# A change to a kernel

A Trainium2 kernel in raw Bass. Each change is traced through the code before it is run; then its result is given, and at the end why.

## The inputs

From the reference program:

~~~python
D_MODEL = 1024
BATCH = 1
SEQ = 1024
DEPTH = 1
EPS = 1e-6
NEG_INF = -1e30
A_HEADS = 8
A_HEAD_DIM = 64
A_WIDTH = A_HEADS * A_HEAD_DIM
DILATED_PATTERNS = ((128, 1), (512, 4), (2048, 16))
A_BLOCK = 64
REL_BUCKETS = 32
REL_MAX_DISTANCE = 1024
B_HEADS = 8
B_Q_LORA = 256
B_KV_LORA = 128
B_QK_NOPE = 64
B_QK_ROPE = 32
B_V_DIM = 64
B_WIDTH = B_HEADS * B_V_DIM
ROPE_THETA = 10000.0
B_Q_BLOCK = 128
MIX_WIDTH = A_WIDTH + B_WIDTH
IN_PROJ_WIDTH = 3 * A_WIDTH + B_Q_LORA + B_KV_LORA + B_QK_ROPE
N_GROUPS = 4
EXPERTS_PER_GROUP = 8
N_EXPERTS = N_GROUPS * EXPERTS_PER_GROUP
TOP_K_IN_GROUP = 2
EXPERT_FF = 256
MOE_BLOCK = 128
DEPTH_2 = 2
N_EVEN = (DEPTH_2 + 1) // 2
N_ODD = DEPTH_2 // 2
RET_HEADS = 4
RET_DK = 64
RET_DV = 128
RET_CHUNK = 128
ROPE_BASE = 10000.0
SB_HEADS = 8
SB_DH = 64
SB_BLOCK = 128
HG_HEADS = 4
HG_DK = 128
HG_DV = 128
HG_CHUNK = 16
LRU_WIDTH = 512
LRU_BLOCKS = 8
LRU_BW = LRU_WIDTH // LRU_BLOCKS
CONV_W = 4
LRU_C = 8.0
RET_QK = RET_HEADS * RET_DK
def setup_inputs(seed=0):
    out = dict(first_inputs(seed))
    for name, value in second_inputs(seed + 1).items():
        if name != "x":
            out[name + "_2"] = value
    return out
def setup_inputs(seed=0):
    import zlib
    import numpy as np
    out = dict(_drawn_inputs(seed))
    spreads = {}
    factors = {'b_router_group': 4.819,
     'b_router_expert': 5.334,
     'conv_b_2': 3.436,
     'lru_b_a_2': 61.721,
     'lru_b_x_2': 33.888,
     'post_norm_w_2': 2.67}
    for name, (base, spread) in spreads.items():
        noise = np.random.default_rng([zlib.crc32(name.encode()), seed]).standard_normal(out[name].shape)
        drawn = base * np.exp(spread * noise) if base else spread * noise
        out[name] = __import__('jax').numpy.asarray(drawn.astype(out[name].dtype))
    for name, factor in factors.items():
        out[name] = (out[name] * factor).astype(out[name].dtype)
    return out
~~~

## The kernel

This version passes the check below. Parts that the changes do not touch are left out, as marked.

~~~python
import math
from contextlib import ExitStack, contextmanager
import numpy as np
import concourse.bass as bass
from concourse import mybir
F32 = mybir.dt.float32
F32R = mybir.dt.float32r
U32 = mybir.dt.uint32
ALU = mybir.AluOpType
ACT = mybir.ActivationFunctionType
AX = mybir.AxisListType
P = 128
D = 1024
S = 1024
NT = S // P
BANK = 512
EPS = 1e-6
NEG = -1e30
class Stage:
    def __init__(self, nc):
        self.nc, self.ctx, self.sems = nc, ExitStack(), []
    def sb(self, name, shape, dt=F32):
        return self.ctx.enter_context(self.nc.sbuf_tensor(name, shape, dt))
    def ps(self, name, shape, dt=F32):
        return self.ctx.enter_context(self.nc.psum_tensor(name, shape, dt))
    def sem(self, name):
        s = self.nc.alloc_semaphore(name)
        self.sems.append(s)
        return s
@contextmanager
def stage(nc):
    st = Stage(nc)
# ... lines 33 to 42 left out
def product(pe, out, n, a, b, before=None):
# ... lines 44 to 49 left out
def project(nc, name, hT, nk, chunks, gain=None):
# ... lines 51 to 63 left out
    with stage(nc) as st:
# ... lines 65 to 72 left out
        hi_ok, lo_ok = st.sem(name + "_hi_ok"), st.sem(name + "_lo_ok")
# ... lines 74 to 76 left out
        with nc.Block() as block:
# ... lines 78 to 113 left out
            def split_hi(act, g):
# ... lines 115 to 117 left out
                if g >= 2:
                    last = groups(chunks[g - 2]) - 1
                    act.wait_ge(mm_done[last], uses[g - 2][last] + 1)
                for k in range(ks[g][1]):
                    if not loads[g]:
                        act.wait_ge(k_in[k], 16)
                    act.activation(w[:, g % 2, HI, k, 0:n], raw[:, g % 2, k, 0:n], ACT.Copy,
                                   scale=1.0 if gain is None else gcol[:, ks[g][0] + k:ks[g][0] + k + 1]).then_inc(hi_ok, 1)
# ... lines 126 to 182 left out
    def __init__(self, nc, st, name, ident, width, loads, groups, hT=None, y_psum=None, post=None,
                 gate=None, expert_rows=None, keep=None, keep_normed=None, ns=2):
        self.ident, self.width, self.loads, self.groups, self.hT, self.ns = ident, width, loads, groups, hT, ns
# ... lines 186 to 190 left out
        sb = lambda n, shape=(P, ns, width), dt=F32: st.sb(name + n, list(shape), dt)
# ... lines 192 to 202 left out
        self.half = sb("_half", (P, 1))
# ... lines 204 to 206 left out
        sem = lambda n: st.sem(name + n)
# ... lines 208 to 212 left out
        self.sq, self.ms_ok, self.rs_ok, self.z_ok, self.sig, self.silu, self.zg_ok = (
            sem(n) for n in ("_sq", "_ms_ok", "_rs_ok", "_z_ok", "_sig", "_silu", "_zg_ok"))
        self.turned, self.hi_ok, self.lo_ok = sem("_turned"), sem("_hi_ok"), sem("_lo_ok")
# ... lines 216 to 407 left out
def norm_rows(nc, name, ident, width, loads, groups, also=None, **options):
# ... lines 409 to 447 left out
def mix_out(nc, name, ident, hT, w_out, gain, front, back, nr=4):
    with stage(nc) as st:
# ... lines 450 to 453 left out
        gain_in, hi_ok, lo_ok, y_done, y_free = (st.sem(name + n) for n in ("_gain_in", "_whi_ok", "_wlo_ok", "_y_done", "_y_free"))
# ... lines 455 to 459 left out
        with nc.Block() as block:
# ... lines 461 to 485 left out
            def scale(k):
# ... lines 487 to 537 left out
        self.ps = st.ps("bt_ps", [P, self.W])
        self.consts_in, self.mm, self.added, self.scaled, self.stored = (
            st.sem("bt_" + n) for n in ("in", "mm", "added", "scaled", "stored"))
# ... lines 541 to 563 left out
    for T in range(peel):
# ... lines 565 to 568 left out
    for T in range(total - TURN + peel, total + lag):
# ... lines 570 to 572 left out
def reached(eng, sem, n):
    if not isinstance(n, int) or n > 0:
        eng.wait_ge(sem, n)
def softmax_attention(nc, name, ident, heads, scale, q_src, k_src, v_src, out, table=None, rope=None):
    DV, T8 = 64, NT
# ... lines 578 to 583 left out
    with stage(nc) as st:
        qraw, kraw = (st.sb(name + n, [P, 2, S]) for n in ("_qraw", "_kraw"))
        qs, kh, kl = (st.sb(name + n, [P, 2, S], F32R) for n in ("_qs", "_kh", "_kl"))
# ... lines 587 to 596 left out
        sps = [st.ps(f"{name}_s{s}", [P, S]) for s in range(2)]
# ... lines 598 to 601 left out
        kr_in, kr_ok, hi_ok, lo_ok, s_done, s_free, max_done, nm_done, p_done = (
            st.sem(name + n) for n in ("_kr_in", "_kr_ok", "_hi_ok", "_lo_ok", "_s_done", "_s_free", "_max", "_nm_done", "_p_done"))
        turned_a, turned_b, pT_a, pT_b = (st.sem(name + n) for n in ("_turned_a", "_turned_b", "_pT_a", "_pT_b"))
# ... lines 605 to 607 left out
        with nc.Block() as block:
# ... lines 609 to 651 left out
            def _(pool):
                def split_lo(u, done, hi):
                    def lo(dst, raw, n, total):
# ... lines 655 to 671 left out
            def _(pe):
                if rope:
                    pe.wait_ge(kr_ok, 3)
                def body(l, T):
                    if active(T, 0, total):
# ... lines 677 to 681 left out
                        for c in range(2):
                            cc = slice(c * BANK, (c + 1) * BANK)
# ... lines 684 to 713 left out
            def _(dve):
                def body(l, T):
                    if active(T, 0, total):
                        u, i = l // T8, l % T8
                        dve.wait_ge(s_done, T + 1)
                        if table is not None:
# ... lines 720 to 723 left out
                            dve.tensor_tensor_reduce(out=sc[:, l % 2, :], in0=sps[l % 2][:, :], in1=wb[:, u, i * P:i * P + S][:, ::-1],
                                                     scale=1.0, scalar=-3e38, op0=ALU.add, op1=ALU.max,
# ... lines 726 to 747 left out
                def lo(dst, raw):
# ... lines 749 to 834 left out
def first_attention(nc, A, C, scr, ident, hT):
# ... lines 836 to 849 left out
    qk = scr["qkT"]
# ... lines 851 to 894 left out
def constants():
    rel = (S - 1) - np.arange(2 * S)
    half, exact = 16, 8
# ... lines 898 to 920 left out
    scale = 64 ** -0.5
# ... lines 922 to 935 left out
NG, NE, FF = 4, 32, 256
# ... lines 937 to 939 left out
def route(nc, ident, hT, A, C, tok_of_slot, slot_out, gates, slots, over, weights):
    with stage(nc) as st:
# ... lines 942 to 948 left out
        ones = st.sb("ro_ones", [P, P])
# ... lines 950 to 956 left out
        kk = st.sb("ro_kk", [P, 8, NT, NE])
# ... lines 958 to 968 left out
        pr = st.ps("ro_pr", [P, BANK])
# ... lines 970 to 1136 left out
def experts(nc, ident, xn, A, tok_of_slot, slot_out, weights):
    out_v = slot_out.rearrange("(p b) n -> p b n", b=NB)
    wgu, wd, w_in = weights.wgu, weights.wd, weights.w_in
    with stage(nc) as st:
# ... lines 1141 to 1154 left out
        consts_in, idx_in = st.sem("ex_consts"), st.sem("ex_idx_in")
# ... lines 1156 to 1158 left out
        turned, xT_ok, gu_ok, sig_ok, hh_ok, h2_ok, hturned, hT_ok, dn_ok, ob_a, ob_b = (
# ... lines 1160 to 1284 left out
def further_blocks(nc, ident, xn, A, tok_of_slot, slot_out, over):
# ... lines 1286 to 1289 left out
    with stage(nc) as st:
# ... lines 1291 to 1302 left out
        consts_in, w_in, idx_ok, x_in, turned, xT_ok, gu_ok, sig_ok, hh_ok, h2_ok, hturned, hT_ok, dn_ok, ob_ok, stored = (
# ... lines 1304 to 1398 left out
SCRATCH.update(x1=(S, D), xn=(S, D), slot_out=(P * NB, D), x2=(S, D))
RH, RDV = 4, 128
def retention(nc, ident, rows_in, C, out):
# ... lines 1402 to 1404 left out
    with stage(nc) as st:
# ... lines 1406 to 1418 left out
        sps = [st.ps(f"re_s{i}", [P, BANK]) for i in range(2)]
        ops = [st.ps(f"re_o{i}", [P, BANK]) for i in range(2)]
        kv = st.ps("re_kv", [P, BANK])
        consts_in, m1, rotated, decayed, turned, T_ok, s_ok, sc_ok, o_ok, kv_ok, state_ok, ob_ok = (
# ... lines 1423 to 1426 left out
        with nc.Block() as block:
# ... lines 1428 to 1458 left out
            def _(pe):
                for s in range(NT + 1):
# ... lines 1461 to 1473 left out
                    if s >= 1:
# ... lines 1475 to 1479 left out
                        for h in range(RH):
                            p0, j = 64 * (h % 2), h // 2
                            mm = pe.matmul(kv[p0:p0 + 64, j * RDV:(j + 1) * RDV], dec[:, t % 4, RH + h, :], v[:, h, :],
                                           start=True, stop=True, skip_group_check=True)
                        mm.then_inc(kv_ok, 1)
                        pe.wait_ge(sc_ok, 2 * (t + 1))
                        pe.wait_ge(state_ok, 2 * t + 1)
                        if t >= 1:
                            pe.wait_ge(ob_ok, 2 * t)
# ... lines 1489 to 1493 left out
                        mm.then_inc(o_ok, 1)
                    if s < NT:
# ... lines 1496 to 1499 left out
                        for h in range(RH):
                            p0, j = 64 * (h % 2), h // 2
                            mm = pe.matmul(sps[h % 2][:, j * P:(j + 1) * P], qkT[p0:p0 + 64, u, 2 + j, :], qkT[p0:p0 + 64, u, j, :],
                                           start=True, stop=True)
                        mm.then_inc(s_ok, 1)
            @block.vector
            def _(dve):
                def decay(t):
                    dve.wait_ge(rotated, 2 * (t + 1))
                    if t >= 4:
                        dve.wait_ge(turned, t - 3)
                        dve.wait_ge(kv_ok, t - 3)
                    dve.tensor_tensor(dec[:, t % 4, :, :], rot[:, t % 4, :, :], rowdec[:, :].unsqueeze(2).to_broadcast([P, QK, 64]),
                                      ALU.mult).then_inc(decayed, 1)
                dve.memset(state[:, 0, :, :], 0.0).then_inc(state_ok, 1)
                dve.wait_ge(consts_in, 64)
                decay(0)
                for s in range(NT + 1):
                    if s < NT:
                        u = s % 2
                        dve.wait_ge(turned, s + 1)
                        if s >= 2:
                            dve.wait_ge(o_ok, s - 1)
# ... lines 1523 to 1526 left out
                    if s >= 1:
                        t = s - 1
                        u = t % 2
                        dve.wait_ge(kv_ok, t + 1)
                        dve.wait_ge(state_ok, 2 * t + 1)
                        if t >= 1:
                            dve.wait_ge(o_ok, t)
                        for j in range(2):
                            dve.scalar_tensor_tensor(out=state[:, 1 - u, j, :], in0=state[:, u, j, :], scalar=gch[:, j:j + 1],
                                                     in1=kv[:, j * RDV:(j + 1) * RDV], op0=ALU.mult, op1=ALU.add).then_inc(state_ok, 1)
                    if s < NT:
                        u = s % 2
                        dve.wait_ge(s_ok, s + 1)
                        for q in range(2):
                            dve.tensor_tensor(by_parity(sc[:, u, :], q), sps[q][:, 0:2 * P].rearrange("p (j n) -> p j n", j=2),
                                              by_parity(dmat[:, :], q), ALU.mult).then_inc(sc_ok, 1)
            @block.scalar
            def _(act):
                for t in range(NT):
                    u = t % 2
                    act.wait_ge(o_ok, t + 1)
                    if t >= 2:
                        act.wait_ge(stored[u], 16 * (t // 2))
                    for q in range(2):
                        act.activation(by_parity(ob[:, u, :], q), ops[q][:, 0:2 * P].rearrange("p (j n) -> p j n", j=2),
                                       ACT.Copy).then_inc(ob_ok, 1)
                    act.wait_ge(ob_ok, 2 * (t + 1))
                    act.dma_start(rows(out, t), ob[:, u, :]).then_inc(stored[u], 16)
                act.wait_ge(stored[0], 64)
                act.wait_ge(stored[1], 64)
def stick_breaking(nc, ident, heads, qkT_in, v_in_d, C, out):
    T8, DV = NT, 64
    total = heads * T8
    widths = [(i + 1) * P for i in range(T8)]
    with stage(nc) as st:
# ... lines 1562 to 1574 stand in the diff
        ops = [st.ps(f"sb_op{s}", [P, BANK]) for s in range(2)]
# ... lines 1576 to 1584 stand in the diff
            return min(i + 1, BANK // P), i + 1
        with nc.Block() as block:
            @block.sync
            def _(sp):
                def load_raw(h, u):
                    for b in range(2):
                        sp.dma_start(qraw[64 * b:64 * b + 64, u, :], qkT_in[bass.ds(h * 64, 64), :]).then_inc(raw_in[u], 16)
                        sp.dma_start(kraw[64 * b:64 * b + 64, u, :], qkT_in[bass.ds(h * 64 + 512, 64), :]).then_inc(raw_in[u], 16)
                def load_v(h, u):
                    sp.dma_start(v[:, u, :, :], v_in_d[:, bass.ds(h * 64, 64)].rearrange("(t p) d -> p t d", p=P)).then_inc(v_in[u], 16)
                def store(h, u):
                    sp.wait_ge(o_done, h * T8 + T8)
# ... lines 1597 to 1602 left out
                sp.dma_start(masks[:, :, :], C["strict"]).then_inc(consts_in, 16)
# ... lines 1604 to 1606 left out
                with sp.Fori(0, heads // 2 - 1) as r:
                    for u in range(2):
                        h = r * 2 + u
                        sp.wait_ge(lo_ok, h * 8 + 8)
                        sp.sem_inc(passed, 1)
                        load_raw(h + 2, u)
                        store(h, u)
                        sp.wait_ge(pv_done, h * T8 + T8)
                        sp.sem_inc(passed, 1)
                        load_v(h + 2, u)
                for u in range(2):
                    store(heads - 2 + u, u)
                for u in range(2):
# ... lines 1620 to 1635 stand in the diff
                        a, b = halves(m % T8)
                        reached(pe, w_ok, T - 2)
                        reached(pe, wT_a, T - 3)
                        reached(pe, wT_b, T - 3)
                        for k in range(b):
                            mm = pe.transpose(tps[:, k * P:(k + 1) * P], w[:, m % 4, k * P:(k + 1) * P], ident[:, :])
                            if k == a - 1 and b > a:
                                mm.then_inc(turned_a, 1)
                        if b > a:
                            mm.then_inc(turned_b, 1)
                        else:
                            mm.then_inc(turned_a, 1)
                            pe.wait_ge(turned_a, T - 2)
                            pe.sem_inc(turned_b, 1)
                    if active(T, 4, total):
                        m = (l - 4) % TURN
                        u, i = m // T8, m % T8
                        if i == 0:
                            pe.wait_ge(v_in[u], T - 4 - 8 * u + 16)
                        reached(pe, o_done, T - 5)
                        reached(pe, wT_a, T - 3)
                        reached(pe, wT_b, T - 3)
# ... lines 1658 to 1662 left out
            @block.scalar
            def _(act):
                def split_hi(u, n_in):
                    act.wait_ge(raw_in[u], n_in)
                    act.activation(qs[:, u, :], qraw[:, u, :], ACT.Copy).then_inc(hi_ok, 4)
                    act.activation(kh[:, u, :], kraw[:, u, :], ACT.Copy).then_inc(hi_ok, 4)
                split_hi(0, 64)
                def body(l, T):
# ... lines 1671 to 1678 stand in the diff
                        reached(act, turned_b, T - 2)
                        if b > a:
                            reached(act, pv_done, T - 4)
                            act.activation(wT[:, m % 2, a * P:b * P], tps[:, a * P:b * P], ACT.Copy).then_inc(wT_b, 1)
# ... lines 1683 to 1691 stand in the diff
                tiles(act, total, 8, 4, body)
            @block.vector
            def _(dve):
                def split_lo(u, n_hi):
                    dve.wait_ge(hi_ok, n_hi)
                    dve.tensor_tensor(qs[64:P, u, :], qraw[64:P, u, :], qs[64:P, u, :].bitcast(F32), ALU.subtract).then_inc(lo_ok, 4)
# ... lines 1698 to 1706 stand in the diff
                        a, _ = halves(m % T8)
                        reached(dve, turned_a, T - 2)
                        reached(dve, pv_done, T - 4)
                        dve.tensor_copy(wT[:, m % 2, 0:a * P], tps[:, 0:a * P]).then_inc(wT_a, 1)
# ... lines 1711 to 1721 stand in the diff
                    if active(T, 4, total):
                        m = (l - 4) % TURN
                        u, i = m // T8, m % T8
                        reached(dve, pv_done, T - 3)
                        if i == 0:
                            dve.wait_ge(stored[u], T - 4 - 8 * u + 16)
                        dve.tensor_copy(o[:, u, i, :], ops[m % 2][:, 0:DV]).then_inc(o_done, 1)
# ... lines 1729 to 1742 stand in the diff
                                           ALU.mult).then_inc(w_ok, 1)
                tiles(pool, total, 8, 0, body)
HH = 4
LEVELS = [64, 32, 16, 8, 4, 2, 1]
def hgrn2(nc, ident, fT_in, v_in, C, out):
    NL = len(LEVELS)
    HB = P // 2
    UC = NT // 2
    U = UC * P
    NU = HH * 2
    NG_ = HH * NT
    LEVELS_OF = ((0,), (1, 2), (3, 4), (5, 6))
    with stage(nc) as st:
        q = st.sb("hg_q", [P, 2, S])
        f = st.sb("hg_f", [P, 2, S])
# ... lines 1758 to 1764 stand in the diff
        mask = st.sb("hg_mask", [P, NL, HB])
        ms = st.sb("hg_ms", [P, 2, NL, HB])
        sT = st.sb("hg_sT", [P, 2, HB])
        cross = st.sb("hg_cross", [P, 2, HB])
        vt, vb = st.sb("hg_vt", [P, 2, NT, P]), st.sb("hg_vb", [P, 2, NT, P])
# ... lines 1770 to 1784 stand in the diff
        def of_unit(buf, n):
            return buf[:, (n // 2) % 2, (n % 2) * U:(n % 2 + 1) * U]
        def chunk(G):
            return G // UC, G // NT, G % NT, slice(G % UC * P, (G % UC + 1) * P)
        def schedule(step, prep):
            for part in range(4):
                prep(0, part)
            prep(1, 0)
            for G in range(NG_ + 1):
                step(G)
                n, part = (G + 1) // UC + 1, (G + 1) % UC
                if G + 1 >= 1 and n < NU:
                    prep(n, part)
        with nc.Block() as block:
            @block.sync
            def _(sp):
# ... lines 1801 to 1806 left out
                def load_qv(h):
                    u = h % 2
                    if h >= 2:
                        sp.wait_ge(o_ok, NT * (h - 1))
                        sp.wait_ge(kv_ok, NT * (h - 1))
                        sp.wait_ge(qb_ok, 2 * (h - 1))
# ... lines 1813 to 1815 left out
                    sp.dma_start(vt[0:HB, u, :, :], vr[0:HB]).then_inc(qv_in[u], 16)
                    sp.dma_start(vb[HB:P, u, :, :], vr[HB:P]).then_inc(qv_in[u], 16)
                load_f(0)
                load_qv(0)
                sp.dma_start(mask[:, :, :], C["levels"]).then_inc(consts_in, 16)
                load_f(1)
                load_qv(1)
                for h in range(HH):
# ... lines 1824 to 1826 left out
                    sp.wait_ge(ob_ok, NT * (h + 1))
# ... lines 1828 to 1831 left out
            def _(act):
                def logs(h, part):
                    fh = f[:, h % 2, :]
                    if part == 0:
                        act.wait_ge(f_in[h % 2], 16 * (h // 2 + 1))
                        if h >= 2:
                            act.wait_ge(s_ok, NT * (h - 1))
                            act.wait_ge(qk_ok, 4 * NL * (h - 1))
                            act.wait_ge(kb_ok, 2 * (h - 1))
                        k_of = kk[:, 2 * h % 4:2 * h % 4 + 2, :].rearrange("p a n -> p (a n)")
                        act.activation(k_of, fh, ACT.Sigmoid, scale=-1.0).then_inc(k_ok, 1)
                    elif part == 1:
                        if h >= 1:
                            act.wait_ge(ln_ok, h)
                        act.activation(az[:, :], fh, ACT.Abs).then_inc(az_ok, 1)
                        act.wait_ge(az_ok, h + 1)
                        act.activation(ez[:, :], az[:, :], ACT.Exp, scale=-1.0).then_inc(ez_ok, 1)
                    else:
                        act.wait_ge(ez_ok, h + 1)
                        if h >= 1:
# ... lines 1852 to 1857 stand in the diff
                        if g >= 2:
                            act.wait_ge(qk_ok, 2 * (g - 1))
                        act.activation(ex[:, g % 2, :], df[:, g % 2, :], ACT.Exp).then_inc(ex_ok, 1)
                    if part == 3:
                        act.wait_ge(b_ok, UC * (n + 1))
                        if n >= 2:
                            act.wait_ge(state_ok, UC * (n - 1))
                            act.wait_ge(qb_ok, n - 1)
                        act.activation(eb[:, n % 2, :], b[:, :], ACT.Exp).then_inc(eb_ok, 1)
                        act.wait_ge(dl_ok, n + 1)
                        if n >= 1:
                            act.wait_ge(kb_ok, n)
                        act.activation(el[:, :], dl[:, :], ACT.Exp).then_inc(el_ok, 1)
                def step(G):
                    if G < NG_:
# ... lines 1873 to 1879 stand in the diff
                        act.activation(kr[:, G % 2, :], tps[:, 0:P], ACT.Copy).then_inc(kr_ok, 1)
                    if G >= 1:
                        _, h, c, _ = chunk(G - 1)
                        if c == 0 and h >= 2:
                            act.wait_ge(stored[h % 2], 16 * (h // 2))
                        act.wait_ge(o_ok, G)
                        act.activation(ob[:, h % 2, c, :], ops[:, 0:P], ACT.Copy).then_inc(ob_ok, 1)
                    if G % NT < 3 and G // NT + 1 < HH:
                        logs(G // NT + 1, G % NT)
                for part in range(3):
                    logs(0, part)
                schedule(step, prep)
            @block.gpsimd
            def _(pool):
                def prep(n, part):
                    if part == 0:
                        pool.wait_ge(qv_in[n // 2 % 2], 64 * (n // 4 + 1))
                        pool.wait_ge(k_ok, n // 2 + 1)
                        if n >= 2:
                            pool.wait_ge(s_ok, UC * (n - 1))
                    for l in LEVELS_OF[part]:
                        g, m = n * NL + l, LEVELS[l]
                        pool.wait_ge(ex_ok, g + 1)
                        for half, src in enumerate((kk[:, n % 4, :], of_unit(q, n))):
                            pool.tensor_tensor(split(qk[:, n % 2, l, :], m)[:, :, half, :], split(src, m)[:, :, half, :],
                                               split(ex[:, g % 2, :], m)[:, :, half, :], ALU.mult).then_inc(qk_ok, 1)
                    if part == 3:
                        if n >= 2:
                            pool.wait_ge(o_ok, UC * (n - 1))
                            pool.wait_ge(turned, UC * (n - 1))
                        pool.wait_ge(eb_ok, n + 1)
                        pool.tensor_tensor(qb[:, n % 2, :], of_unit(q, n), eb[:, n % 2, :], ALU.mult).then_inc(qb_ok, 1)
                        pool.wait_ge(el_ok, n + 1)
                        pool.tensor_tensor(kb[:, n % 2, :], kk[:, n % 4, :], el[:, :], ALU.mult).then_inc(kb_ok, 1)
                pool.memset(vt[HB:P, :, :, :], 0.0).then_inc(halves_ok, 1)
                pool.wait_ge(halves_ok, 1)
                pool.memset(vb[0:HB, :, :, :], 0.0).then_inc(halves_ok, 1)
                pool.wait_ge(halves_ok, 2)
                pool.memset(cross[HB:P, :, :], 0.0).then_inc(halves_ok, 1)
                pool.wait_ge(halves_ok, 3)
                schedule(lambda G: None, prep)
            @block.vector
            def _(dve):
                dve.memset(ones[:, :], 1.0).then_inc(ones_ok, 1)
                dve.wait_ge(ones_ok, 1)
                def prep(n, part):
                    if part == 0:
                        dve.wait_ge(ln_ok, n // 2 + 1)
                        dve.scalar_tensor_tensor(out=lf[:, :], in0=of_unit(f, n), scalar=0.0,
                                                 in1=ln[:, n % 2 * U:(n % 2 + 1) * U], op0=ALU.min,
                                                 op1=ALU.subtract).then_inc(lf_ok, 1)
                        dve.wait_ge(lf_ok, n + 1)
                        if n >= 1:
                            dve.wait_ge(eb_ok, n)
                        for c in range(UC):
# ... lines 1935 to 1953 stand in the diff
                        dve.wait_ge(consts_in, 16)
                    if G < NG_:
                        dve.wait_ge(s_ok, G + 1)
                        dve.tensor_tensor(ms[:, G % 2, :, :].rearrange("p l n -> p (l n)"), sps[G % 2][:, 0:NL * HB],
                                          mask[:, :, :].rearrange("p l n -> p (l n)"), ALU.mult).then_inc(ms_ok, 1)
                        dve.wait_ge(ms_ok, G + 1)
                        if G >= 2:
                            dve.wait_ge(o_ok, G - 1)
                        dve.reduce_sum(sT[:, G % 2, :], ms[:, G % 2, :, :].rearrange("p l n -> p n l"), AX.X).then_inc(sT_ok, 1)
                    if G >= 1:
                        n, h, c, cc = chunk(G - 1)
                        dve.wait_ge(kv_ok, G)
                        if c == 0:
                            dve.wait_ge(state0, h + 1)
                        if G >= 2:
                            dve.wait_ge(state_ok, G - 1)
                            dve.wait_ge(o_ok, G - 1)
                        dve.wait_ge(eb_ok, n + 1)
                        dve.scalar_tensor_tensor(out=state[:, (c + 1) % 2, :], in0=state[:, c % 2, :],
                                                 scalar=eb[:, n % 2, cc.stop - 1:cc.stop], in1=kvs[:, 0:P],
                                                 op0=ALU.mult, op1=ALU.add).then_inc(state_ok, 1)
                    if G % NT == 0 and G < NG_:
                        if G:
                            dve.wait_ge(state_ok, G)
                        dve.memset(state[:, 0, :], 0.0).then_inc(state0, 1)
                schedule(step, prep)
            @block.tensor
            def _(pe):
                for G in range(NG_ + 1):
                    if G < NG_:
                        n, h, c, cc = chunk(G)
                        if G % UC == 0:
                            pe.wait_ge(qk_ok, 2 * NL * (n + 1))
                            pe.wait_ge(kb_ok, n + 1)
                            pe.wait_ge(qb_ok, n + 1)
                        if G >= 2:
# ... lines 1990 to 1996 stand in the diff
                                          start=True, stop=True, skip_group_check=True)
                        for b0, half in ((0, lo), (HB, hi)):
                            mm = pe.matmul(sps[G % 2][b0:b0 + HB, (NL - 1) * HB:NL * HB], kk[:, n % 4, half],
                                           q[:, h % 2, c * P + b0:c * P + b0 + HB], start=True, stop=True, skip_group_check=True)
                        mm.then_inc(s_ok, 1)
                        if G >= 1:
                            pe.wait_ge(kr_ok, G)
                        pe.transpose(tps[:, 0:P], kb[:, n % 2, cc], ident[:, :]).then_inc(turned, 1)
                    if G >= 1:
                        n, h, c, cc = chunk(G - 1)
                        pe.wait_ge(kr_ok, G)
                        if G >= 2:
                            pe.wait_ge(state_ok, G - 1)
                        pe.matmul(kvs[:, 0:P], kr[:, (G - 1) % 2, :], vv[:, h % 2, c, :], start=True, stop=True).then_inc(kv_ok, 1)
                        if c == 0:
                            pe.wait_ge(state0, h + 1)
                        if G >= 2:
                            pe.wait_ge(ob_ok, G - 1)
                        pe.matmul(ops[:, 0:P], qb[:, n % 2, cc], state[:, c % 2, :], start=True, stop=False, skip_group_check=True)
                        pe.wait_ge(sT_ok, G)
                        pe.wait_ge(cross_ok, G)
                        if G == 1:
                            pe.wait_ge(halves_ok, 3)
                        u = (G - 1) % 2
                        pe.matmul(ops[0:HB, 0:P], sT[:, u, :], vt[:, h % 2, c, :], start=False, stop=True, skip_group_check=True)
                        pe.matmul(ops[HB:P, 0:P], sT[:, u, :], vb[:, h % 2, c, :], start=False, stop=False, skip_group_check=True)
                        pe.matmul(ops[HB:P, 0:P], cross[:, u, :], vv[:, h % 2, c, :], start=False, stop=True,
                                  skip_group_check=True).then_inc(o_ok, 1)
def rg_lru(nc, xT_in, A, hT):
    NTI = 4
    with stage(nc) as st:
# ... lines 2028 to 2037 left out
        pa, px = st.ps("lr_pa", [P, S]), st.ps("lr_px", [P, S])
        consts_in, cleared, e_ok, d, conv, mm, r_ok, ig_ok, u1_ok, c8_ok, a_ok, th_ok, m2_ok, mu_ok, sg_ok, gs_ok, pads = (
            st.sem("lr_" + n) for n in ("consts", "cleared", "e_ok", "step", "conv", "mm", "r_ok", "ig_ok", "u1_ok", "c8_ok", "a_ok",
                                        "th_ok", "m2_ok", "mu_ok", "sg_ok", "gs_ok", "pads"))
        wab_in, hg_ok, hi_ok, lo_ok = (st.sem("lr_" + n) for n in ("wab_in", "hg_ok", "hi_ok", "lo_ok"))
        x_in = [st.sem(f"lr_x_in{u}") for u in range(2)]
        g_in = [st.sem(f"lr_g_in{u}") for u in range(2)]
        with nc.Block() as block:
            @block.sync
            def _(sp):
# ... lines 2048 to 2056 left out
                for j in range(4):
                    sp.dma_start(cw[:, :, j], A["conv_w_2"][0, j, :].rearrange("(t p) -> p t", p=P), **slow).then_inc(consts_in, 16)
                for dst, name in ((cb, "conv_b_2"), (ba, "lru_b_a_2"), (bx, "lru_b_x_2"), (lam, "lru_lambda_2")):
                    sp.dma_start(dst[:, :], A[name][0].rearrange("(t p) -> p t", p=P), **slow).then_inc(consts_in, 16)
# ... lines 2061 to 2068 left out
            def _(pool):
# ... lines 2070 to 2074 left out
                for t in range(NTI):
                    pool.wait_ge(hi_ok, t + 1)
                    pool.tensor_tensor(hT[:, LO, 4 + t, :], hg[:, t % 2, :], hT[:, HI, 4 + t, :].bitcast(F32),
                                       ALU.subtract).then_inc(lo_ok, 1)
# ... lines 2079 to 2204 left out
SCRATCH.update(erows=(S, 1536), sqkT=(1024, S), srows=(S, 1024), ret=(S, 512), stick=(S, 512), x3=(S, D),
               oT=(2048, S), orows=(S, 1024), hc=(S, 512))
def build(nc, A, C, out):
    scr = {n: nc.dram_tensor("scr_" + n, s, F32, kind="Internal").ap() for n, s in SCRATCH.items()}
    with ExitStack() as ctx:
        ident = ctx.enter_context(nc.sbuf_tensor("ident", [P, P], F32))
# ... lines 2211 to 2233 left out
~~~

## The check

Each version is built for the chip and then run in the instruction-level simulator with its race detector on. The run must end, and the outputs must be finite and agree with the reference within bounds. A version can fail by a data race, a semaphore race, a deadlock, NaN or inf, wrong values, a read of memory that it has not written, or a refusal by the build. The simulator fills memory that was never written with NaN and refuses most reads of bytes that still belong to an earlier tile.

## Change 1, to the kernel above

~~~diff
--- before.py
+++ after.py
@@ -1562,13 +1562,14 @@
         qraw, kraw = (st.sb("sb_" + n, [P, 2, S]) for n in ("qraw", "kraw"))
         qs, kh, kl = (st.sb("sb_" + n, [P, 2, S], F32R) for n in ("qs", "kh", "kl"))
         v = st.sb("sb_v", [P, 2, NT, DV])
-        om = st.sb("sb_om", [P, 2, S])
         be = st.sb("sb_be", [P, 4, S])
         pr = st.sb("sb_pr", [P, 2, S + 1])
         w = st.sb("sb_w", [P, 4, S])
         wT = st.sb("sb_wT", [P, 2, S])
         ones = st.sb("sb_ones", [P, S])
         masks = st.sb("sb_masks", [P, 2, P])
+        far = st.sb("sb_far", [P, P], F32R)
+        eye = st.sb("sb_eye", [P, P], F32R)
         o = st.sb("sb_ob", [P, 2, NT, DV])
         sps = [st.ps(f"sb_s{s}", [P, S]) for s in range(2)]
         tps = st.ps("sb_t", [P, S])
@@ -1576,9 +1577,9 @@
         raw_in = [st.sem(f"sb_raw_in{s}") for s in range(2)]
         v_in = [st.sem(f"sb_v_in{s}") for s in range(2)]
         stored = [st.sem(f"sb_stored{s}") for s in range(2)]
-        (consts_in, ones_ok, hi_ok, lo_ok, z_ok, om_ok, be_ok, om_masked, be_masked, pr_ok, w_ok, turned_a, turned_b,
+        (consts_in, ones_ok, far_ok, hi_ok, lo_ok, z_ok, om_ok, be_ok, pr_ok, w_ok, turned_a, turned_b,
          wT_a, wT_b, pv_done, o_done) = (
-            st.sem("sb_" + n) for n in ("consts", "ones_ok", "hi_ok", "lo_ok", "z_ok", "om_ok", "be_ok", "om_masked", "be_masked",
+            st.sem("sb_" + n) for n in ("consts", "ones_ok", "far_ok", "hi_ok", "lo_ok", "z_ok", "om_ok", "be_ok",
                                         "pr_ok", "w_ok", "turned_a", "turned_b", "wT_a", "wT_b", "pv_done", "o_done"))
         passed = st.sem("sb_passed")
         def halves(i):
@@ -1620,16 +1621,20 @@
                     sp.wait_ge(stored[u], 16 * (heads // 2 + 1))
             @block.tensor
             def _(pe):
+                pe.wait_ge(far_ok, 2)
                 def body(l, T):
                     if active(T, 0, total):
                         u, i = l // T8, l % T8
                         if i == 0:
                             pe.wait_ge(lo_ok, T + 8)
-                        reached(pe, be_ok, T - 1)
+                        reached(pe, pr_ok, T - 1)
                         for c0 in range(0, widths[i], BANK):
                             cc = slice(c0, min(widths[i], c0 + BANK))
+                            last = cc.stop == widths[i]
                             pe.matmul(sps[l % 2][:, cc], qs[:, u, i * P:(i + 1) * P], kh[:, u, cc], start=True, stop=False)
-                            mm = pe.matmul(sps[l % 2][:, cc], qs[:, u, i * P:(i + 1) * P], kl[:, u, cc], start=False, stop=True)
+                            mm = pe.matmul(sps[l % 2][:, cc], qs[:, u, i * P:(i + 1) * P], kl[:, u, cc], start=False, stop=not last)
+                            if last:
+                                mm = pe.matmul(sps[l % 2][:, i * P:(i + 1) * P], eye[:, :], far[:, :], start=False, stop=True)
                         mm.then_inc(z_ok, 1)
                     if active(T, 3, total):
                         m = (l - 3) % TURN
@@ -1671,8 +1676,10 @@
                     if active(T, 0, total):
                         n = widths[l % T8]
                         act.wait_ge(z_ok, T + 1)
-                        reached(act, pr_ok, T - 1)
-                        act.activation(om[:, l % 2, 0:n], sps[l % 2][:, 0:n], ACT.Sigmoid, scale=-0.125).then_inc(om_ok, 1)
+                        reached(act, w_ok, T - 3)
+                        act.activation(be[:, l % 4, 0:n], sps[l % 2][:, 0:n], ACT.Sigmoid, scale=0.125).then_inc(be_ok, 1)
+                        act.wait_ge(be_ok, T + 1)
+                        act.activation(sps[l % 2][:, 0:n], sps[l % 2][:, 0:n], ACT.Sigmoid, scale=-0.125).then_inc(om_ok, 1)
                     if active(T, 3, total):
                         m = (l - 3) % TURN
                         a, b = halves(m % T8)
@@ -1683,9 +1690,6 @@
                         else:
                             act.sem_inc(wT_b, 1)
                     if active(T, 0, total):
-                        n = widths[l % T8]
-                        reached(act, w_ok, T - 3)
-                        act.activation(be[:, l % 4, 0:n], sps[l % 2][:, 0:n], ACT.Sigmoid, scale=0.125).then_inc(be_ok, 1)
                         if l % T8 == 3 and active(T + 5, 0, total):
                             u = 1 - l // T8
                             split_hi(u, (T + 5 - 8 * u) * 4 + 64)
@@ -1698,9 +1702,11 @@
                     dve.tensor_tensor(kl[:, u, :], kraw[:, u, :], kh[:, u, :].bitcast(F32), ALU.subtract).then_inc(lo_ok, 4)
                 dve.memset(ones[:, :], 1.0).then_inc(ones_ok, 1)
                 dve.memset(pr[:, :, S:S + 1], 1.0).then_inc(ones_ok, 1)
+                dve.tensor_copy(eye[:, :], ident[:, :]).then_inc(far_ok, 1)
+                dve.wait_ge(consts_in, 16)
+                dve.tensor_scalar(far[:, :], masks[:, 1, :], NEG, None, ALU.mult).then_inc(far_ok, 1)
                 split_lo(0, 8)
                 dve.wait_ge(ones_ok, 2)
-                dve.wait_ge(consts_in, 16)
                 def body(l, T):
                     if active(T, 3, total):
                         m = (l - 3) % TURN
@@ -1711,11 +1717,8 @@
                     if active(T, 0, total):
                         n = widths[l % T8]
                         dve.wait_ge(om_ok, T + 1)
-                        d = om[:, l % 2, n - P:n]
-                        dve.tensor_tensor(d, d, masks[:, 1, :], ALU.max).then_inc(om_masked, 1)
-                        dve.wait_ge(om_masked, T + 1)
                         reached(dve, w_ok, T - 1)
-                        dve.tensor_tensor_scan(pr[:, l % 2, S - n:S][:, ::-1], om[:, l % 2, 0:n][:, ::-1], ones[:, 0:n], 1.0,
+                        dve.tensor_tensor_scan(pr[:, l % 2, S - n:S][:, ::-1], sps[l % 2][:, 0:n][:, ::-1], ones[:, 0:n], 1.0,
                                                ALU.mult, ALU.mult).then_inc(pr_ok, 1)
                         if l % T8 == 4 and active(T + 4, 0, total):
                             split_lo(1 - l // T8, T + 4 + 8)
@@ -1729,14 +1732,10 @@
                 tiles(dve, total, 8, 4, body)
             @block.gpsimd
             def _(pool):
-                pool.wait_ge(consts_in, 16)
                 def body(l, T):
                     if active(T, 0, total):
                         n = widths[l % T8]
                         pool.wait_ge(be_ok, T + 1)
-                        d = be[:, l % 4, n - P:n]
-                        pool.tensor_tensor(d, d, masks[:, 0, :], ALU.mult).then_inc(be_masked, 1)
-                        pool.wait_ge(be_masked, T + 1)
                         pool.wait_ge(pr_ok, T + 1)
                         reached(pool, turned_b, T - 3)
                         pool.tensor_tensor(w[:, l % 4, 0:n], be[:, l % 4, 0:n], pr[:, l % 2, S - n + 1:S + 1],
@@ -1758,7 +1757,7 @@
         vv = st.sb("hg_v", [P, 2, NT, P])
         kk = st.sb("hg_k", [P, 4, U])
         az, ez, ln = (st.sb("hg_" + n, [P, S]) for n in ("az", "ez", "ln"))
-        lf, b, dl, el = (st.sb("hg_" + n, [P, U]) for n in ("lf", "b", "dl", "el"))
+        b, dl, el = (st.sb("hg_" + n, [P, U]) for n in ("b", "dl", "el"))
         df, ex, eb, qb, kb = (st.sb("hg_" + n, [P, 2, U]) for n in ("df", "ex", "eb", "qb", "kb"))
         qk = st.sb("hg_qk", [P, 2, NL, U])
         ones = st.sb("hg_ones", [P, P])
@@ -1770,15 +1769,16 @@
         kr = st.sb("hg_kr", [P, 2, P])
         state = st.sb("hg_state", [P, 2, P])
         ob = st.sb("hg_ob", [P, 2, NT, P])
-        sps = [st.ps(f"hg_s{i}", [P, 2 * BANK]) for i in range(2)]
+        sps = [st.ps(f"hg_s{i}", [P, BANK]) for i in range(2)]
         tps, ops, kvs = st.ps("hg_t", [P, BANK]), st.ps("hg_o", [P, BANK]), st.ps("hg_kv", [P, BANK])
+        lf, bm = st.ps("hg_lf", [P, U]), st.ps("hg_bm", [P, U])
         f_in = [st.sem(f"hg_f_in{u}") for u in range(2)]
         qv_in = [st.sem(f"hg_qv_in{u}") for u in range(2)]
         stored = [st.sem(f"hg_stored{u}") for u in range(2)]
         (consts_in, ones_ok, k_ok, az_ok, ez_ok, ln_ok, lf_ok, b_ok, df_ok, ex_ok, qk_ok, dl_ok, eb_ok, el_ok, qb_ok, kb_ok,
-         s_ok, ms_ok, sT_ok, cross_ok, halves_ok, turned, kr_ok, o_ok, kv_ok, state_ok, ob_ok, state0) = (
+         s_ok, ms_ok, sT_ok, cross_ok, halves_ok, bm_ok, turned, kr_ok, o_ok, kv_ok, state_ok, ob_ok, state0) = (
             st.sem("hg_" + n) for n in ("consts", "ones_ok", "k_ok", "az_ok", "ez_ok", "ln_ok", "lf_ok", "b_ok", "df_ok", "ex_ok",
-                                        "qk_ok", "dl_ok", "eb_ok", "el_ok", "qb_ok", "kb_ok", "s_ok", "ms_ok", "sT_ok", "cross_ok", "halves_ok", "turned",
+                                        "qk_ok", "dl_ok", "eb_ok", "el_ok", "qb_ok", "kb_ok", "s_ok", "ms_ok", "sT_ok", "cross_ok", "halves_ok", "bm_ok", "turned",
                                         "kr_ok", "o_ok", "kv_ok", "state_ok", "ob_ok", "state0"))
         def split(x, m):
             return x.rearrange("p (n h m) -> p n h m", h=2, m=m)
@@ -1852,6 +1852,11 @@
                             act.wait_ge(lf_ok, 2 * h)
                         act.activation(ln[:, :], ez[:, :], ACT.Ln, bias=1.0).then_inc(ln_ok, 1)
                 def prep(n, part):
+                    if part == 0:
+                        act.wait_ge(b_ok, UC * (n + 1))
+                        if n >= 1:
+                            act.wait_ge(dl_ok, n)
+                        act.activation(bm[:, :], b[:, :], ACT.Copy).then_inc(bm_ok, 1)
                     for l in LEVELS_OF[part]:
                         g = n * NL + l
                         act.wait_ge(df_ok, 2 * (g + 1))
@@ -1873,7 +1878,7 @@
                         act.wait_ge(s_ok, G + 1)
                         if G >= 2:
                             act.wait_ge(o_ok, G - 1)
-                        act.activation(cross[0:HB, G % 2, :], sps[G % 2][0:HB, BANK:BANK + HB], ACT.Copy).then_inc(cross_ok, 1)
+                        act.activation(cross[0:HB, G % 2, :], sps[G % 2][0:HB, NL * HB:], ACT.Copy).then_inc(cross_ok, 1)
                         act.wait_ge(turned, G + 1)
                         if G >= 2:
                             act.wait_ge(kv_ok, G - 1)
@@ -1935,19 +1940,21 @@
                             cc = slice(c * P, (c + 1) * P)
                             dve.tensor_tensor_scan(b[:, cc], ones[:, :], lf[:, cc], 0.0, ALU.mult, ALU.add).then_inc(b_ok, 1)
                         dve.wait_ge(b_ok, UC * (n + 1))
+                        dve.wait_ge(bm_ok, n + 1)
                     for l in LEVELS_OF[part]:
                         g, m = n * NL + l, LEVELS[l]
                         if g >= 2:
                             dve.wait_ge(ex_ok, g - 1)
                         bv, dv = split(b[:, :], m), split(df[:, g % 2, :], m)
-                        mid = bv[:, :, 0, m - 1:m].to_broadcast([P, U // (2 * m), m])
+                        mid = split(bm[:, :], m)[:, :, 0, m - 1:m].to_broadcast([P, U // (2 * m), m])
                         dve.tensor_tensor(dv[:, :, 0, :], mid, bv[:, :, 0, :], ALU.subtract).then_inc(df_ok, 1)
                         dve.tensor_tensor(dv[:, :, 1, :], bv[:, :, 1, :], mid, ALU.subtract).then_inc(df_ok, 1)
                     if part == 3:
                         bc = b[:, :].rearrange("p (n m) -> p n m", m=P)
+                        last = bm[:, :].rearrange("p (n m) -> p n m", m=P)[:, :, P - 1:P].to_broadcast([P, UC, P])
                         if n >= 1:
                             dve.wait_ge(el_ok, n)
-                        dve.tensor_tensor(dl[:, :].rearrange("p (n m) -> p n m", m=P), bc[:, :, P - 1:P].to_broadcast([P, UC, P]), bc,
+                        dve.tensor_tensor(dl[:, :].rearrange("p (n m) -> p n m", m=P), last, bc,
                                           ALU.subtract).then_inc(dl_ok, 1)
                 def step(G):
                     if G == 0:
@@ -1990,7 +1997,7 @@
                             pe.wait_ge(ms_ok, G - 1)
                             pe.wait_ge(cross_ok, G - 1)
                         lo, hi = slice(cc.start, cc.start + HB), slice(cc.start + HB, cc.stop)
-                        pe.matmul(sps[G % 2][0:HB, BANK:BANK + HB], qk[:, n % 2, 0, lo], qk[:, n % 2, 0, hi], start=True, stop=True)
+                        pe.matmul(sps[G % 2][0:HB, NL * HB:], qk[:, n % 2, 0, lo], qk[:, n % 2, 0, hi], start=True, stop=True)
                         for l in range(1, NL):
                             for b0, half in ((0, lo), (HB, hi)):
                                 pe.matmul(sps[G % 2][b0:b0 + HB, (l - 1) * HB:l * HB], qk[:, n % 2, l, half], qk[:, n % 2, l, half],
~~~

### Trace

1. Hunks in order.
 - Stick buffers: `om` goes; `far` and `eye`, both [P,P] F32R, arrive.
 - Stick semaphores: `om_masked` and `be_masked` go; `far_ok` arrives.
 - Stick PE: `far_ok` wait; `sps` reuse now gated on `pr_ok`; a third matmul adds `far` to the diagonal block.
 - Stick ACT: `be` first, then sigmoid in place in `sps`.
 - Stick DVE: makes `eye` and `far`; the scan reads `sps`.
 - Stick Pool: masking goes.
 - hgrn2: `lf` moves to PSUM; new PSUM `bm`, semaphore `bm_ok`; `sps` shrinks from two banks to one each; the cross block moves to columns `NL * HB:`.
 - hgrn2 ACT copies `b` to `bm`; DVE reads `bm` for `mid` and `last`.

2. Space. Stick PSUM: `sps` 2x2 banks, `tps` 2, `ops` 2, total 8, unchanged. SBUF loses 8 KiB per partition (`om`) and gains 1 KiB. hgrn2: U = 4*128 = 512 fp32, one bank. `sps` 2, `tps`, `ops`, `kvs` 3, `lf`, `bm` 2, total 7 of 8. SBUF loses `lf`. Space closes.

3. Are `eye` and `far` ready for the first matmul? DVE does `tensor_copy(eye...)` and `tensor_scalar(far...)`, each +1 on `far_ok`, the second after `consts_in` 16. `pe.wait_ge(far_ok, 2)` comes before the body and needs both. DVE reaches these lines without waiting on PE, so no cycle. `ident` is also the operand of the existing transposes; its fill is in left-out lines.

4. Does the mask matmul hit the right columns? i=0: width 128, one chunk 0:128, last, block 0:128. i=3: chunk 0:512, block 384:512. i=4: chunks 0:512 and 512:640, only the second last, block 512:640. i=7: last chunk 512:1024, block 896:1024. It is always in the bank whose bits the preceding start set, so `start=False` accumulates. The stopping matmul names fewer columns than the starting one, but the same bank and all quadrants; on the chip `last_mm` has no effect per the Trainium skill (PSUM), and how a group check counts it is not printed. `z_ok` is attached to this last matmul.

5. Values. eye.T @ far = far, either -1e30 or -0. Where the mask is 1, `be` = sigmoid(-1.25e29) = 0, and `om` = sigmoid(+1.25e29) = 1, which is what `max` with 1 gave. Where it is 0, z is unchanged. Products 0 * -1e30 are finite zeros. `masks[:, 0]` was a multiplier on `be`; from its name and use it is the complement of plane 1, though the constant's lines are left out. No NaN appears.

6. `sps` slot order in stick. ACT reads z into `be`, waits `be_ok` T+1, then overwrites in place with `om_ok`. DVE scans after `om_ok` T+1. PE at tile T waits `pr_ok` T-1, the scan of tile T-2, the last user of the slot. T=2 needs 1; T=10 needs 9. The removed `pr_ok` wait on ACT is carried by `z_ok`. The scan has one PSUM input (`sps`) and one SBUF input (`ones`), within VectorE's limit of one PSUM tensor.

7. `be` and `pr` slots. ACT's `be[l%4]` waits `w_ok` T-3, tile T-4's product. Pool reads `be` after `be_ok` T+1 and `pr` after `pr_ok` T+1. DVE keeps `w_ok` T-1 before reusing `pr`. Pool no longer reads `masks`, so its dropped `consts_in` wait is unneeded.

8. Can the earlier `w_ok` wait on ACT deadlock? At T=4 ACT needs `w_ok` 1: tile 0's product, needing `be_ok` 1, `pr_ok` 1 and `turned_b` 1-4 (skipped). All come from iteration 0. At T=10 it needs tile 6's product, which needs `turned_b` 3. ACT and DVE finished that iteration's work earlier. PE issues z before its transposes, so the chain only looks back. Closed.

9. hgrn2 `lf` and `bm`. DVE writes `lf` in fp32, waits `lf_ok`, and scans with `ones` from SBUF. ACT `prep(n,0)` waits `b_ok` 4(n+1), then `dl_ok` n, and copies. DVE waits `bm_ok` n+1 before the first `mid`. Overwriting `bm` for n=1 needs `dl_ok` 1, the final reader; ACT has also passed every `df_ok` of n=0. `b` is rewritten only after `eb_ok` n and after DVE passed `bm_ok`. In each subtraction only `mid` or `last` is from PSUM; `bv`, `bc` are SBUF.

10. Is there a cycle through `bm_ok`? `prep(2,0)` runs after `step(3)`. ACT needs `b_ok` 12; DVE needs `ln_ok` 2, from `logs(1,2)` in ACT's step 2. DVE's step 3 needs `s_ok` 4 and `kv_ok` 3, the latter needing `kr_ok` 3 from ACT's step 2. No wait points forward. For n=7, `prep(7,0)` follows step 23; `ln_ok` 4 came from `logs(3,2)` at step 18. Closed.

11. The score bank. Levels use columns 0:384, the last level 384:448, cross 448:512, so bytes are disjoint and exactly fill 512. Every matmul is start and stop, so a later `first_mm` clears bits nobody accumulates on. PE reuse at G waits both `ms_ok` G-1 and `cross_ok` G-1, covering both readers of G-2.

12. Who reads that bank, and are they ordered? ACT: `act.wait_ge(s_ok, G + 1)`, `o_ok` G-1, then `activation(cross[0:HB...], sps[G % 2][0:HB, NL * HB:])`. DVE: `dve.wait_ge(s_ok, G + 1)`, then `tensor_tensor(ms..., sps[G % 2][:, 0:NL * HB], ...)`. Before, cross began at column 512, a second bank. Now both touch one bank, partitions 0:64, quadrants 0 and 1. The Trainium skill's PSUM page states that two engines on one bank and quadrant at once raise `PSUM_COLLISION`, ScalarE read with VectorE read and disjoint columns included.

13. Does anything else order the two? At G=0 both wait `s_ok` 1. ACT does not wait on `ms_ok` before its read; DVE does not wait on `cross_ok` before its own. For G=2, ACT's `o_ok` 1 implies `sT_ok` 1, only DVE's read of G=0. At G=16 ACT's `o_ok` 15 implies `sT_ok` 15, tile 14. DVE's later `o_ok` wait follows its read. Thus the two reads of tile G are unordered at every G, and one event releases both. By contrast the stick `tps` read is split between ACT and DVE at column 512, a bank edge.

14. Weighing. Stick changes and the `bm` path close. The open fault is the unordered ACT and DVE access to one bank in hgrn2, a bank conflict under the race detector. The remaining doubt is whether the detector counts two reads as a conflict; data would be right if it did not. The forecast is a race in hgrn2 on `sps[G % 2]`, first possible at G=0.

Verdict before the run: it fails with a data race (chance of passing: 30 in 100).

### Result

The version failed with a data race.

~~~text
PsumBankConflict: PSUM bank conflict (core 0): Activation READ(hg_s0) and the earlier DVE READ(hg_s0) both use PSUM bank 0, partitions 0-31, and nothing orders them: the earlier instruction is DVE instruction #1701 and engine Activation is only synchronized with DVE instructions through #1700.
Prior Instruction I-17778 : DVE TensorTensor wait:S[hg_s_ok]>=1 out=[dt.float32@hg_ms_set:[[896, 128], [1, 448]]] in=[dt.float32@hg_s0_set:[[512, 128], [1, 448]], dt.float32@hg_mask_set:[[448, 128], [1, 448]]] op=AluOpType.mult  update:S[hg_ms_ok]++1
Current Instruction I-16993 : ACT Activation wait:S[hg_s_ok]>=1 out=[dt.float32@hg_cross_set:[[128, 64], [1, 64]]] in=[dt.float32@hg_s0_set+448:[[512, 64], [1, 64]], 0, 1, 0] func=ActivationFunctionType.Copy  update:S[hg_cross_ok]++1
~~~

## Trying a fix

Steps 12 and 13 found this fault. In the message, DVE instruction #1701 (I-17778) reads `hg_s0` columns 0:448, Activation (I-16993) reads from 448 at G=0, and Activation is synchronized only through #1700. A repair must order each tile's pair of reads.

~~~diff
--- before.py
+++ after.py
@@ -1879,4 +1879,5 @@
                         if G >= 2:
                             act.wait_ge(o_ok, G - 1)
+                        act.wait_ge(ms_ok, G + 1)
                         act.activation(cross[0:HB, G % 2, :], sps[G % 2][0:HB, NL * HB:], ACT.Copy).then_inc(cross_ok, 1)
                         act.wait_ge(turned, G + 1)
~~~

The wait on `ms_ok` G+1 puts ACT's read after DVE's multiply on that tile, and PE's waits on `ms_ok` and `cross_ok` G-1 keep guarding the slot. The risk is a cycle, but DVE reaches that multiply on ACT results issued before step G, among them `bm_ok`, `ex_ok`, `ln_ok`, `kr_ok` G-1. No space changes. A fault hidden behind the first, in unprinted lines or in the stick changes, is the remaining doubt. Chance of passing: 85 in 100.

The patched version passed the check.

The run confirms that `act.wait_ge(ms_ok, G + 1)` closes the fault; the patched version was not run on a chip. The patch cures it by real order, giving up the overlap of the two reads, while `lf` and `bm` stay in PSUM. "A repair must order" is too strong: reads of two different banks need no order. By the printed waits the reverse order would serve too, though it was not run: `cross_ok` G+1 awaited before DVE's multiply.

## Why change 1 failed

The Trainium skill's PSUM page sets the unit of conflict: two engines may not use one bank and quadrant at the same time, even when both only read disjoint columns. Before the change, the cross block started at column `BANK`, so ACT and DVE read different banks and needed no order between them.

The results on a chip could be harmed (not run): that page reports `PSUM_COLLISION` and wrong data for ScalarE and VectorE reads that overlap in time.

The trace in hindsight. The forecast of the trace was right, and steps 12 and 13 decided it. Recounted: 6 * 64 = 384, then 448 and 512; hgrn2 uses 2 + 3 + 2 = 7 banks; n=7 is prepared after step 23. The result settles step 14's doubt whether the detector counts two reads. Step 5 rests on left-out mask constants, step 3 on the left-out fill of `ident`, and step 4 on an unprinted group check. Step 4's remark that the stopping matmul names fewer columns than the starting one is false at i=0 and i=4: there the last chunk is 128 columns wide and both name the same columns. The patched version keeps those stick lines and passed.

To carry over. When a change packs PSUM blocks closer to free banks, list the engines that read or write each resulting bank and quadrant, and look for an order, made by one wait or a chain of them, between the accesses of every two engines, two reads and disjoint columns included. A shared wait on the producing matmul orders neither reader against the other.
